# A change to a kernel

A Trainium2 kernel in raw Bass. Each change is traced through the code before it is run; then its result is given, and at the end why.

## The inputs

From the reference program:

~~~python
D_MODEL = 1024
BATCH = 1
SEQ = 256
DEPTH = 1
D_MIX = D_MODEL
D_MLSTM = D_MIX // 2
D_DIFF = D_MIX - D_MLSTM
ML_HEADS = 4
ML_HD = D_MLSTM // ML_HEADS
CONV_W = 4
CHUNK = 128
DA_HEADS = 4
DA_VD = D_DIFF // DA_HEADS
DA_QD = DA_VD // 2
Q_BLOCK = 128
REL_BUCKETS = 32
REL_MAX_DIST = 128
N_GROUPS = 4
EXP_PER_GROUP = 8
N_EXPERTS = N_GROUPS * EXP_PER_GROUP
TOP_K_FINE = 2
D_FF_EXP = 512
EPS = 1e-6
SUBLN_EPS = 1e-5
IN_COLS = 3 * D_MLSTM + 3 * D_DIFF
DEPTH_2 = 2
SSD_D_INNER = D_MODEL
SSD_HEADDIM = 64
SSD_HEADS = SSD_D_INNER // SSD_HEADDIM
SSD_GROUPS = 2
SSD_HPG = SSD_HEADS // SSD_GROUPS
SSD_STATE = 128
SSD_CONV = 4
SSD_CHUNK = 128
SSD_CONV_DIM = SSD_D_INNER + 2 * SSD_GROUPS * SSD_STATE
RET_HEADS = 4
RET_QK_DIM = 128
RET_HEAD_V = D_MODEL // RET_HEADS
RET_CHUNK = 128
ROPE_BASE = 10000.0
ATT_Q_HEADS = 16
ATT_KV_HEADS = 2
ATT_GROUP = ATT_Q_HEADS // ATT_KV_HEADS
ATT_HEAD_DIM = D_MODEL // ATT_Q_HEADS
WINDOW = 128
ATT_BLOCK = 128
N_BRANCH = 3
D_FF = 2816
def setup_inputs(seed=0):
    out = dict(first_inputs(seed))
    for name, value in second_inputs(seed + 1).items():
        if name != "x":
            out[name + "_2"] = value
    return out
def setup_inputs(seed=0):
    import zlib
    import numpy as np
    out = dict(_drawn_inputs(seed))
    spreads = {}
    factors = {'b_rg': 2.87, 'attn_sinks_2': 6.082}
    for name, (base, spread) in spreads.items():
        noise = np.random.default_rng([zlib.crc32(name.encode()), seed]).standard_normal(out[name].shape)
        drawn = base * np.exp(spread * noise) if base else spread * noise
        out[name] = __import__('jax').numpy.asarray(drawn.astype(out[name].dtype))
    for name, factor in factors.items():
        out[name] = (out[name] * factor).astype(out[name].dtype)
    return out
~~~

## The kernel

This version passes the check below. Parts that the changes do not touch are left out, as marked.

~~~python
from contextlib import ExitStack, contextmanager
import math
import concourse.bass as bass
import numpy as np
from concourse import mybir
P = 128
T = 256
TT = T // P
D = 1024
KT = D // P
UNIT = 2048
SLOTS = 6
# ... lines 13 to 15 left out
EXPERTS = 32
GROUPS = 4
PER_GROUP = 8
FE = 512
CAP = 32
PASSES = T // CAP
QUAD = 4
QUADS = EXPERTS // QUAD
# ... lines 24 to 59 left out
    out, at = {}, 0
# ... lines 61 to 70 left out
        assert name not in where, name
# ... lines 72 to 140 left out
MID_SPLIT = (("z.0", "xdt", "xbc.3"), ("z.1", "ro", "rkT.1"), ("z.2", "columns", "dt"), ("z.3", "xdt", "z.0"),
# ... lines 142 to 190 left out
        (b, use), (of, held_use) = self.where[job], self.where[held]
# ... lines 192 to 194 left out
class Units:
    def __init__(self, landed_sems, parts_sem, units, slots, base, parts_base, B, l=None):
        self.landed_sems, self.parts_sem, self.base, self.B, self.l = landed_sems, parts_sem, base, B, l
        self.parts_base, self.slots = parts_base, slots
        self.names = [n for n, _ in units]
        self.ends = dict(units)
        self.index = {n: i for i, n in enumerate(self.names)}
# ... lines 202 to 204 left out
    def slot(self, name):
        return self.slots[self.index[name]]
# ... lines 207 to 209 left out
        return max(j for j, of in enumerate(self.slots) if of == s)
    def landed(self, name):
# ... lines 212 to 216 left out
    def given_back(self, name):
        if self.ends[name] is not None:
            return self.B.filled(self.ends[name])
        n = self.parts_base + self.part[name] + 1
        return self.parts_sem, (n if self.l is None else self.l * len(self.part) + n)
# ... lines 222 to 227 left out
class Flags:
    def __init__(self, make, prefix, per, l=None, before={}):
        self.make, self.prefix, self.per, self.l, self.before = make, prefix, per, l, before
        self.sems, self.raised, self.asked = {}, {}, {}
    def sem(self, name):
        if name not in self.sems:
            self.sems[name] = self.make(f"{self.prefix}{name}")
        return self.sems[name]
    def __getitem__(self, name):
        self.raised[name] = self.raised.get(name, 0) + 1
        return self.sem(name)
    def at(self, name, k=1):
        self.asked[name] = max(k, self.asked.get(name, 0))
        n = k + self.before.get(name, 0)
        assert n > 0, name
        return self.sem(name), (n if self.l is None else self.l * self.per.get(name, 1) + n)
# ... lines 244 to 248 left out
class Progress:
# ... lines 250 to 256 left out
    def sem(self, name):
        if name not in self.loads:
            self.loads[name] = self.make(name)
        return self.loads[name]
    def __getitem__(self, name):
        engine = self.where[name][0]
        self.raised[engine].append(name)
        return self.sems[engine]
    def at(self, name, k=1):
        engine, counts = self.where[name]
        return self.sems[engine], counts[k - 1]
    def settle(self):
        for engine, names in self.flat.items():
            assert self.raised[engine] == names, (engine, self.raised[engine])
class Chain:
    def __init__(self, engine, sem, base=0, per=0, l=None):
        self.engine, self.sem, self.base, self.per, self.l, self.n = engine, sem, base, per, l, 0
    def __call__(self, ins):
        self.n += 1
        n = self.base + self.n
        ins.then_inc(self.sem, 1)
        self.engine.wait_ge(self.sem, n if self.l is None else self.l * self.per + n)
# ... lines 279 to 282 left out
def split(ap, n):
    return ap.rearrange("p (n b) -> p n b", n=n)
class Memory:
    def __init__(self, area):
        self.area, self.at, self.high = area, 0, 0
    def take(self, n):
        ap = self.area[:, self.at:self.at + n]
        self.at += n
        self.high = max(self.high, self.at)
        return ap
def square_sums(act, x, scratch, sums, flag):
    for t in range(TT):
        act.activation(scratch[:, t, :], x[:, t, :], ACT.Square, scale=D ** -0.5, accum_out=sums[:, t:t + 1]).then_inc(flag(), 1)
# ... lines 296 to 329 left out
def project_columns(pe, B, U, ps, ring, job, unit, moving, ready=None):
    B.claim(pe, job)
    pe.wait_ge(*U.landed(unit))
    w = ring[U.slot(unit)].rearrange("p (k n) -> p k n", k=KT)
# ... lines 334 to 340 left out
def project_rows(pe, B, U, ps, ring, jobs, units, held):
    for u, unit in enumerate(units):
        pe.wait_ge(*U.landed(unit))
        w = ring[U.slot(unit)].rearrange("p (k n) -> p k n", k=KT // 2)
        for t in range(TT):
            if u == 0:
                B.claim(pe, jobs[t])
            for k in range(KT // 2):
                kk = u * (KT // 2) + k
                mm = pe.matmul(ps[B.bank(jobs[t])][:], held[:, kk, t * P:(t + 1) * P], w[:, k, :],
                               start=kk == 0, stop=kk == KT - 1)
            if u == 1:
# ... lines 353 to 358 stand in the diff
            wait_too(i)
        before = U.before(i)
        if before is not None:
            sp.wait_ge(*U.given_back(U.names[before]))
        elif U.l is not None:
# ... lines 364 to 371 stand in the diff
    act.wait_ge(F.sem("const_in"), 16)
    def first_unit(name):
        home = HIGH_HOME[name]
        earlier = [n for n in FIRST_SPLIT[:FIRST_SPLIT.index(name)] if HIGH_HOME[n] == home]
        if earlier:
            act.wait_ge(*U.given_back(earlier[-1]))
        act.wait_ge(*U.landed(name))
        act.activation(m.high[home], m.ring[U.slot(name)], ACT.Copy).then_inc(F["unit_hi"], 1)
    def evict(job, dst):
        act.wait_ge(*B.filled(job))
# ... lines 382 to 450 left out
    act.wait_ge(*F.at("ym", 1))
# ... lines 452 to 454 left out
    act.wait_ge(*F.at("ym", 2))
# ... lines 456 to 465 left out
    act.activation(m.junk, m.x[:, 0, :], ACT.Square, scale=D ** -0.5, accum_out=m.ss[:, 0:1]).then_inc(F["n2.ss"], 1)
# ... lines 467 to 469 left out
    act.wait_ge(*F.at("n2.ss"))
    act.activation(m.junk, m.x[:, 1, :], ACT.Square, scale=D ** -0.5, accum_out=m.ss[:, 1:2]).then_inc(F["n2.ss"], 1)
    act.wait_ge(*F.at("lg_max"))
    for t in range(TT):
        act.activation(m.r.eg[:, t, :], m.r.lg[:, t, 0:4], ACT.Exp, bias=m.r.nmg[:, t:t + 1],
                       accum_out=m.r.sg[:, t:t + 1]).then_inc(F["lg_exp"], 1)
    act.wait_ge(*F.at("le_diff"))
    act.activation(m.r.e2, m.r.e2, ACT.Exp).then_inc(F["le_exp"], 1)
# ... lines 478 to 484 left out
def first_pool(pool, step, m, B, F):
    step(pool.memset(m.half, -0.5))
    pool.wait_ge(F.sem("const_in"), 16)
    for t in range(TT):
        pool.wait_ge(*F.at("n1.ss", t + 1))
# ... lines 490 to 494 left out
    for t in range(TT):
        pool.wait_ge(*F.at("n2.ss", t + 1))
        root_of_mean_of(pool, step, m, m.ss, t, F["n2.rstd"])
def first_vector(dve, step, m, ps, B, U, F, M):
    p = m.p
    dve.memset(m.cpad[:, :, 0:3], 0.0).then_inc(F["pad"], 1)
    dve.wait_ge(F.sem("x_in"), 16)
    for t in range(TT):
        dve.wait_ge(*F.at("n1.rstd", t + 1))
        dve.tensor_scalar(m.xn[:, t, :], m.x[:, t, :], m.ss[:, t:t + 1], None, ALU.mult).then_inc(F["n1.xn"], 1)
    def first_unit(name):
        slot = U.slot(name)
        dve.wait_ge(*F.at("unit_hi", FIRST_SPLIT.index(name) + 1))
        dve.tensor_tensor(m.ring_r[slot], m.ring[slot], m.high[HIGH_HOME[name]].bitcast(F32),
                          ALU.subtract).then_inc(F["unit_lo"], 1)
    dve.wait_ge(F.sem("const_in"), 16)
# ... lines 511 to 516 left out
    dve.wait_ge(F.sem("params"), 16)
# ... lines 518 to 522 left out
    dve.tensor_tensor(wroute, wroute, bc(p["g2"], [P, KT, 36]), ALU.mult).then_inc(F["wroute"], 1)
# ... lines 524 to 536 left out
    dve.wait_ge(*B.filled("gates"))
# ... lines 538 to 540 left out
    dve.tensor_scalar(frow[0:4, :], gate[32:36, 0:T], p["bf"][32:36, :], None, ALU.add).then_inc(B.free("gates"), 1)
    dve.wait_ge(*B.drained("gates"))
# ... lines 543 to 639 left out
    def gated(i):
        c = slice(2 * i, 2 * i + 2)
        dve.wait_ge(*B.drained(f"z.{i}"))
        dve.scalar_tensor_tensor(out=m.yT[:, c, :], in0=m.ez[:, c, :], scalar=1.0, in1=m.yT[:, c, :], op0=ALU.add,
                                 op1=ALU.mult).then_inc(F["ym"], 1)
# ... lines 645 to 678 left out
    def normal_rows(t):
        for n in range(2):
            dve.wait_ge(*B.drained(f"out.{n}.{t}"))
        dve.wait_ge(*F.at("n2.rstd", t + 1))
        dve.tensor_scalar(m.xn[:, t, :], m.x[:, t, :], m.ss[:, t:t + 1], None, ALU.mult).then_inc(F["n2.xn"], 1)
    normal_rows(0)
    dve.wait_ge(*F.at("n2.rstd", 2))
# ... lines 686 to 712 left out
def first_tensor(pe, m, ps, B, U, F):
    ident = m.c["ident"]
    ring = m.ring
    pe.wait_ge(F.sem("const_in"), 16)
    turn_rows(pe, B, [f"n1.{i}" for i in range(4)], ps, m.xn, ident, F, "n1")
    def first_unit(name, k):
        pe.wait_ge(*F.at("unit_lo", FIRST_SPLIT.index(name) + 1))
# ... lines 720 to 747 left out
    pe.wait_ge(F.sem("params"), 16)
# ... lines 749 to 768 left out
    mm.then_inc(B.full("gates"), 1)
# ... lines 770 to 891 left out
    def route(t):
        for k in range(KT):
            if k % 2 == 0:
                i = k // 2
                pe.wait_ge(*(F.at(("xcols", "xcols_act")[i % 2], i // 2 + 1) if t == 0 else B.drained(f"n2.{i}")))
# ... lines 897 to 915 left out
def spread_rows(pe, B, ps, job, rows, ident, n, first):
    B.claim(pe, job)
    for k in range(2):
        mm = pe.matmul(ps[B.bank(job)][:, k * T:(k + 1) * T], ident[0:n, first + k:first + k + 1].to_broadcast([n, P]),
                       rows[0:n, :], start=True, stop=True)
    mm.then_inc(B.full(job), 1)
def keep_clock(pe, m, bank, n):
    for _ in range(n):
        pe.matmul(bank[:, 0:T], m.c["ones"][:, 0:P], m.c["ones"], start=True, stop=True)
def route_tensor(pe, m, ps, B, F):
    keep_clock(pe, m, ps[B.bank("n2.2")], 11)
    pe.wait_ge(*F.at("chosen"))
    B.claim(pe, "rank")
    bank, chosen, before, ones = ps[B.bank("rank")], m.r.chosen, m.c["before"], m.c["ones"][:, 0:P]
    pe.matmul(bank[:, 0:32], before, chosen[:, 0, :], start=True, stop=True)
    pe.matmul(bank[:, 32:64], ones, chosen[:, 0, :], start=True, stop=False)
    pe.matmul(bank[:, 32:64], before, chosen[:, 1, :], start=False, stop=True)
    pe.matmul(bank[:, 64:96], ones, chosen[:, 0, :], start=True, stop=False)
    pe.matmul(bank[:, 64:96], ones, chosen[:, 1, :], start=False, stop=True).then_inc(B.full("rank"), 1)
    keep_clock(pe, m, ps[B.bank("n2.2")], 3)
def first_of(dve, step, values, best, prior, out, top):
    n = values.shape[2]
    step(dve.tensor_tensor(out, values, bc(best, [P, TT, n]), ALU.is_equal))
# ... lines 939 to 941 left out
def route_vector(dve, step, m, ps, B, F, M, meanwhile):
    r = m.r
    dve.wait_ge(*B.filled("route"))
    for t in range(TT):
        ins = dve.scalar_tensor_tensor(out=r.lg[:, t, :], in0=ps[B.bank("route")][:, t * 36:(t + 1) * 36],
                                       scalar=m.ss[:, t:t + 1], in1=m.p["broute"], op0=ALU.mult, op1=ALU.add)
    ins.then_inc(B.free("route"), 1)
    dve.wait_ge(*B.drained("route"))
    step(dve.tensor_reduce(r.best1, r.lg[:, :, 0:4], AX.X, ALU.max))
    dve.tensor_scalar(r.nmg, r.best1, -1.0, None, ALU.mult).then_inc(F["lg_max"], 1)
    first_of(dve, step, r.lg[:, :, 0:4], r.best1, m.c["prior4"], r.group, r.best)
    full = [P, TT, GROUPS, PER_GROUP]
    def by_group(rows):
        return rows.rearrange("p t (g j) -> p t g j", g=GROUPS)
    step(dve.tensor_tensor(r.by_group, by_group(r.lg[:, :, 4:36]), bc(r.group, full), ALU.mult))
    step(dve.tensor_reduce(r.le, r.by_group.rearrange("p t g j -> p t j g"), AX.X, ALU.add))
    step(dve.tensor_reduce(r.best1, r.le, AX.X, ALU.max))
    first_of(dve, step, r.le, r.best1, m.c["prior8"], r.hot1, r.best)
    step(dve.scalar_tensor_tensor(out=r.le, in0=r.hot1, scalar=NEG, in1=r.le, op0=ALU.mult, op1=ALU.add))
    step(dve.tensor_reduce(r.best2, r.le, AX.X, ALU.max))
    first_of(dve, step, r.le, r.best2, m.c["prior8"], r.hot2, r.best)
    step(dve.tensor_tensor(r.le, r.hot1, r.hot2, ALU.add))
    dve.tensor_tensor(by_group(r.chosen), bc(r.group, full), r.le.unsqueeze(2).to_broadcast(full),
                      ALU.mult).then_inc(F["chosen"], 1)
    meanwhile()
    dve.tensor_tensor(r.e2, r.best2, r.best1, ALU.subtract).then_inc(F["le_diff"], 1)
    step(dve.memset(r.ranks[:, :, PASSES * EXPERTS:], -1.0))
    dve.wait_ge(*F.at("chosen"))
    dve.wait_ge(*B.filled("rank"))
    bank = ps[B.bank("rank")]
    step(dve.scalar_tensor_tensor(out=r.rank, in0=bank[:, 0:64].rearrange("p (t e) -> p t e", t=TT), scalar=1.0,
                                  in1=r.chosen, op0=ALU.add, op1=ALU.mult))
    dve.tensor_reduce(r.most, bank[:, 64:96], AX.X, ALU.max).then_inc(B.free("rank"), 1)
    step(dve.tensor_scalar(r.ranks[:, :, 0:EXPERTS], r.rank, m.c["first"][:, 0:1], None, ALU.subtract))
    moe_select(dve, m, m.sel, 0).then_inc(M["sel"], 1)
    for t in range(TT):
        ins = dve.tensor_tensor(r.ranks[:, t, EXPERTS:PASSES * EXPERTS].rearrange("p (q e) -> p q e", q=PASSES - 1),
                                r.rank[:, t, :].unsqueeze(1).to_broadcast([P, PASSES - 1, EXPERTS]),
                                bc(m.c["first"][:, 1:], [P, PASSES - 1, EXPERTS]), ALU.subtract)
    step(ins)
    dve.wait_ge(*B.drained("rank"))
    step(dve.tensor_tensor(r.over, bc(r.most, [P, PASSES]), m.c["first"], ALU.is_ge))
    step(dve.tensor_reduce(r.passes, r.over, AX.X, ALU.add))
    dve.tensor_scalar(r.turns_i, r.passes, float(QUADS), None, ALU.mult).then_inc(F["passes"], 1)
    dve.wait_ge(*F.at("lg_exp", 2))
    dve.wait_ge(*F.at("le_exp"))
    step(dve.tensor_scalar(r.w1, r.e2, 1.0, None, ALU.add))
    step(dve.tensor_tensor(r.sg, r.sg, r.w1, ALU.mult))
    step(dve.reciprocal(r.w1, r.sg))
    step(dve.tensor_tensor(r.w2, r.e2, r.w1, ALU.mult))
    step(dve.tensor_tensor(r.hot1, r.hot1, bc(r.w1, [P, TT, PER_GROUP]), ALU.mult))
    step(dve.tensor_tensor(r.hot2, r.hot2, bc(r.w2, [P, TT, PER_GROUP]), ALU.mult))
    step(dve.tensor_tensor(r.hot1, r.hot1, r.hot2, ALU.add))
    step(dve.tensor_tensor(by_group(r.gates[:, :, 0:EXPERTS]), bc(r.group, full), r.hot1.unsqueeze(2).to_broadcast(full),
                           ALU.mult))
    raise_ahead(dve, M, "vector")
    for g in range(2):
        dve.wait_ge(M["gathered"], g + 1)
        gather_columns(dve, m, ps, g).then_inc(M["columns"], 1)
    for t in range(TT):
        ins = dve.tensor_copy(r.gates[:, t, EXPERTS:].rearrange("p (q e) -> p q e", q=PASSES - 1),
# ... lines 1003 to 1030 stand in the diff
    at = turn * QUAD
    cols = m.r.ranks[:, :, bass.ds(at, QUAD)]
    o = out.rearrange("p t (e s) -> p t e s", e=QUAD)
    for t in range(TT):
        ins = dve.tensor_tensor(o[:, t], m.c["slot"].rearrange("p (e s) -> p e s", e=QUAD),
                                bc(cols[:, t, :], [P, QUAD, CAP]), ALU.is_equal)
    return ins
AHEAD = {"vector": ("hidden",) + 3 * ("added",), "scalar": ("rows",), "tensor": ("turned", "hid_turned", "summed")}
def since(n):
    return n + 1
# ... lines 1041 to 1045 left out
def moe_vector(dve, m, ps, M):
    r = m.r
    turns = dve.value_load(r.turns_i[0:1, 0:1], min_val=QUADS, max_val=QUADS * PASSES)
    with dve.Fori(0, turns) as i:
# ... lines 1050 to 1054 left out
        for t in range(TT):
            o = m.selg[:, t].rearrange("p (e s) -> p e s", e=QUAD)
            ins = dve.tensor_tensor(o, o, bc(r.gates[:, t, bass.ds(i * QUAD, QUAD)], [P, QUAD, CAP]), ALU.mult)
        ins.then_inc(M["selg"], 1)
        dve.wait_ge(M["gate_silu"], i + 1)
        dve.wait_ge(M["used"], (i + 1) * LOADS + DOWN_UNIT)
        dve.wait_ge(M["hid_turned"], since(i))
        dve.tensor_tensor(m.hid, m.eg, ps[UP][:], ALU.mult).then_inc(M["hidden"], 1)
# ... lines 1063 to 1070 left out
    return turns
# ... lines 1072 to 1074 left out
def moe_scalar(act, m, ps, M):
    raise_ahead(act, M, "scalar")
    turns = act.value_load(m.r.turns_i[0:1, 0:1], min_val=QUADS, max_val=QUADS * PASSES)
    with act.Fori(0, turns) as i:
        act.wait_ge(M["used"], (i + 1) * LOADS + UP_UNIT)
        act.wait_ge(M["hidden"], since(i))
        act.activation(m.eg, ps[GATE][:], ACT.Silu).then_inc(M["gate_silu"], 1)
# ... lines 1082 to 1086 left out
        for n in range(2):
            act.wait_ge(M["used"], (i + 1) * LOADS + DOWN_UNIT + 4 * (n + 1))
            act.activation(m.ym[:, n * 512:(n + 1) * 512], ps[DOWN + n][:], ACT.Copy).then_inc(M["rows"], 1)
    return turns
# ... lines 1091 to 1098 left out
def moe_tensor(pe, m, ps, F, M, landed):
# ... lines 1100 to 1102 left out
    pe.wait_ge(*F.at("n2.xn", 2))
    moe_gather(pe, m, ps, M)
    pe.wait_ge(*F.at("passes"))
    turns = pe.value_load(m.r.turns_i[0:1, 0:1], min_val=QUADS, max_val=QUADS * PASSES)
    def unit(i, u):
        pe.wait_ge(landed[landing(u)], lands(i, u))
        return split(m.expert_slots[slot_of(u)], QUAD)
    def rows_of(e):
        return slice(e * CAP, (e + 1) * CAP)
    with pe.Fori(0, turns) as i:
        pe.wait_ge(M["hidden"], since(i))
        for first, bank in ((0, GATE), (UP_UNIT, UP)):
            for k in range(KT):
                if bank == GATE and k % 4 == 0:
                    pe.wait_ge(M["columns"], i * 2 + k // 4 + 1)
                w = unit(i, first + k)
                for e in range(QUAD):
                    mm = pe.matmul(ps[bank][rows_of(e), :], m.hc[:, k, rows_of(e)], w[:, e, :], start=k == 0,
                                   stop=k == KT - 1)
                mm.then_inc(M["used"], 1)
# ... lines 1123 to 1136 left out
        def sums(n):
            pe.wait_ge(M["rows"], since(i * 2 + n + 1))
            for t in range(TT):
                if n == 1:
                    pe.wait_ge(M["added"], added_since(i * 4 + t + 1))
                pe.matmul(ps[(SUM, TURN)[t]][:], m.selgT[:, t * P:(t + 1) * P], m.ym[:, n * 512:(n + 1) * 512],
                          start=True, stop=True).then_inc(M["summed"], 1)
        for n in range(2):
            for f in range(4):
                w = unit(i, DOWN_UNIT + n * 4 + f)
                for e in range(QUAD):
                    mm = pe.matmul(ps[DOWN + n][rows_of(e), :], m.hidT[:, f * P + e * CAP:f * P + (e + 1) * CAP],
                                   w[:, e, :], start=f == 0, stop=f == 3)
                mm.then_inc(M["used"], 1)
                if (n, f) == (1, 0):
                    sums(0)
        sums(1)
# ... lines 1154 to 1162 stand in the diff
            load(units[0], quad)
# ... lines 1164 to 1201 stand in the diff
    with sp.Fori(1, turns) as i:
        quad = i % QUADS
        for units in EXPERT_LOADS:
            load_when_read(i, units, bass.ds(quad, 1))
    return turns
BEFORE = {"f1": "f2", "mx": "f1", "f2": "mx"}
def passes_of(stationary, moving):
    return ((stationary[0], moving[0]), (stationary[0], moving[1]), (stationary[1], moving[0]))
def sofar(f, n):
    return n if f == "f2" else 0
def unit_hi(act, m, U, F, names, j, his):
    if j >= len(his):
        act.wait_ge(*U.given_back(names[j - len(his)]))
    act.wait_ge(*U.landed(names[j]))
    act.activation(his[j % len(his)], m.ring[U.slot(names[j])], ACT.Copy).then_inc(F["unit_hi"], 1)
def unit_lo(dve, m, U, F, f, names, j, his):
    slot = U.slot(names[j])
    dve.wait_ge(*F.at("unit_hi", SPLIT_BEFORE[f] + j + 1))
    dve.tensor_tensor(m.ring_r[slot], m.ring[slot], his[j % len(his)].bitcast(F32), ALU.subtract).then_inc(
        F["unit_lo"], 1)
def unit_parts(pe, m, U, F, f, names, j, his, k):
    pe.wait_ge(*F.at("unit_lo", SPLIT_BEFORE[f] + j + 1))
    return [v.rearrange("p (k n) -> p k n", k=k) for v in (his[j % len(his)], m.ring_r[U.slot(names[j])])]
# ... lines 1225 to 1249 left out
def whole_half(pe, B, U, ps, m, job, unit, t, ready=None, between=None):
    pe.wait_ge(*U.landed(unit))
    w = m.ring[U.slot(unit)].rearrange("p (k n) -> p k n", k=KT)
# ... lines 1253 to 1263 left out
def ffn_unit_names(f):
    return [n for n, _ in ffn_units(f)]
# ... lines 1266 to 1285 left out
def ffn_tensor(pe, m, ps, B, U, F, f):
    units = ffn_unit_names(f)
# ... lines 1288 to 1301 left out
    def out_matmuls(parts, kk, n, t):
        job = f"{f}.out.{n}.{t}"
        turns = passes_of([x[:, kk, t * P:(t + 1) * P] for x in (m.hid_r, m.hidlo_r)],
# ... lines 1305 to 1330 left out
def ffn_scalar(act, step, m, ps, B, U, F, f, gain, next_unit, next_columns):
    units = ffn_split_names(f)
# ... lines 1333 to 1354 left out
    if next_unit:
        for j in range(NEXT_UNITS[f]):
            act.wait_ge(*U.given_back(units[len(units) - NEXT_HOME[f] + j]))
# ... lines 1358 to 1381 left out
def bridge_scalar(act, m, ps, B, F, f, next_columns):
    for n, t in OUT_ORDER:
# ... lines 1384 to 1387 left out
        if n == 1:
# ... lines 1389 to 1391 left out
            act.activation(m.xn[:, t, :], m.x[:, t, :], ACT.Square, scale=D ** -0.5,
                           accum_out=m.ss[:, t:t + 1]).then_inc(F[f"{f}.ss"], 1)
def ffn_vector(dve, step, m, ps, B, U, F, f, gain, post, next_unit, next_columns, post_landed=None):
    units = ffn_split_names(f)
# ... lines 1396 to 1438 left out
def bridge_vector(dve, m, ps, B, F, f, post, weight, next_columns):
    def scaled(t):
        dve.wait_ge(*F.at(f"{f}.rstd", t + 1))
        dve.tensor_scalar(m.xn[:, t, :], m.x[:, t, :], m.ss[:, t:t + 1], None, ALU.mult).then_inc(F[f"{f}.xn"], 1)
# ... lines 1443 to 1462 left out
def bridge_pool(pool, step, m, F, f):
    for t in range(TT):
# ... lines 1465 to 1469 left out
        pool.wait_ge(*F.at(f"{f}.ss", t + 1))
# ... lines 1471 to 1483 left out
def mix_tensor(pe, m, ps, B, U, F):
    ident, ring = m.c["ident"], m.ring
# ... lines 1486 to 1499 left out
    def split_rows(jobs, f, units, j, his, held, ready=None):
# ... lines 1501 to 1731 left out
def mid_unit_scalar(act, m, B, U, F, j):
    name, _, read = MID_SPLIT[j]
    act.wait_ge(*B.filled(read))
    act.wait_ge(*U.landed(name))
    act.activation(m.mid_r[j], m.ring[U.slot(name)], ACT.Copy).then_inc(F["unit_hi"], 1)
# ... lines 1737 to 1744 left out
def mix_scalar(act, step, m, ps, B, U, F, next_unit, next_columns):
    lp = m.lp
    def unit(j):
# ... lines 1748 to 1822 left out
    act.activation(m.omean, m.ov, ACT.Copy, scale=-1.0 / T).then_inc(F["o_mean"], 1)
    step(act.activation(m.oshift, m.ov, ACT.Copy, scale=-T ** -1.5))
# ... lines 1825 to 1915 left out
    def end_unit(j):
# ... lines 1917 to 1919 left out
        act.wait_ge(*U.landed(END_SPLIT[j]))
        act.activation(m.ehi_r[j], m.ring[U.slot(END_SPLIT[j])], ACT.Copy).then_inc(F["unit_hi"], 1)
# ... lines 1922 to 1951 left out
    at = 2 * ((i + 2) % 4)
# ... lines 1953 to 1978 left out
def mix_vector(dve, step, m, ps, B, U, F, next_unit, next_columns):
    lp = m.lp
    def unit(j):
# ... lines 1982 to 2033 left out
    for at in (32, 64, 96):
# ... lines 2035 to 2187 left out
    dve.tensor_scalar(m.srs, ps[B.bank("ssum")][:, 0:T], 1.0 / D, EPS, ALU.mult, ALU.add).then_inc(B.free("ssum"), 1)
# ... lines 2189 to 2226 left out
    bridge_vector(dve, m, ps, B, F, "mx", m.post[:, 0:D], 1.0, next_columns)
    for j in range(NEXT_UNITS["mx"]):
        next_unit(j)
LAYER_PER = {f"{f}.{n}": k for f in ("f1", "mx", "f2")
             for n, k in (("ss", 2), ("rstd", 2), ("xn", 2), ("pss", 4), ("prstd", 2), ("x", 2))}
# ... lines 2232 to 2238 left out
LAYER_BEFORE = {f"f2.{n}": 2 for n in ("pss", "prstd", "x", "ss", "rstd", "xn")}
DVE_STEPS, ACT_STEPS, POOL_STEPS = 121, 3, 19
def lay_out(sb, both):
    m = type("Views", (), {})()
    m.x = sb("x", [P, TT, D], F32)[:]
    m.half = sb("minus_half", [P, 8], F32)[:]
    m.ss = sb("sums", [P, TT], F32)[:]
    m.pr = sb("post_roots", [P, TT], F32)[:]
    m.halves = split(sb("half_sums", [P, 2 * TT], F32)[:], 2)
    at, n = offsets(CONST)
    m.const = sb("const", [P, n], F32)
# ... lines 2250 to 2261 stand in the diff
                                sb_f32r("work_parts", 2 * FT * T + 2 * KT * T + HI_BUFFERS * UNIT))
    m.mh_r = rows_r.rearrange("p (t k n) -> p t k n", t=TT, k=KT)
    m.hT, m.hrows, m.hT_r = split(hT, KT), split(hT, TT), split(hT_r, KT)
    m.ring, m.ring_r = ([v[:, s * UNIT:(s + 1) * UNIT] for s in range(SLOTS)] for v in (ring, ring_r))
    S = Memory(area)
# ... lines 2267 to 2277 stand in the diff
    m.p = {k: m.first_area[:, o:o + w] for k, (o, w) in first.items()}
    m.gcols = m.p["g2"]
# ... lines 2280 to 2296 stand in the diff
    assert at >= first["wmq"][0] and low_at + 2 * UNIT <= W.at
    m.high = {"L": area_r[:, low_at:low_at + UNIT], "M": area_r[:, low_at + UNIT:low_at + 2 * UNIT],
              "P": area_r[:, at:at + n], "R": rows_r}
    m.xlo_first_r = split(rows_r, KT)
    m.yhi_first_r = m.hT_r
# ... lines 2302 to 2315 stand in the diff
    rows_low = [rest.take(T) for _ in range(3)]
    assert rest.at <= UNIT
    halves = [[split(slot[:, i * 1024:(i + 1) * 1024], 4) for i in range(2)] for slot in area_slots]
    (mq, mk), (qd, kd) = halves[1], halves[2]
    m.dp = [v.rearrange("p (c h k) -> p c h k", c=2, h=H1) for v in (area_slots[4][:, 0:1024], area_slots[3])]
    v, vd = halves[5]
    m.cols = {"mq": mq, "mk": mk, "qd": qd, "kd": kd, "v": v, "vd": vd}
    m.cv, m.ez = [split(W.take(4 * T), 4) for _ in range(2)]
    m.frow = rows_low + [W.take(T) for _ in range(3)]
    me = W.take(H1 * 3 * P)
    m.me = split(me, H1)
    m.gcol, m.em = W.take(16), W.take(8)
    m.daT = split(W.take(3 * 4 * P), 3)
    m.xT = split(area[:, W.at:W.at + KT * T], KT)
    hm, hsq, yd = [W.take(8 * P) for _ in range(3)]
    dsq = me[:, 0:8 * P]
    m.hm, m.hsq, m.ydh, m.dsqh = [split(v, 8) for v in (hm, hsq, yd, dsq)]
    m.yd, m.dsq = split(yd, TT), split(dsq, TT)
    yT = W.take(KT * T)
# ... lines 2335 to 2341 stand in the diff
    m.hid_r, m.hidlo_r, m.both_r = split(R.take(FT * T), FT), split(R.take(FT * T), FT), split(R.take(KT * 2 * T), KT)
    m.whi_r = [shared_r[0], shared_r[1], hT_r, shared_r[2]]
    W.at = R.at
    m.fe = [W.take(T) for _ in range(2)]
    m.hfull = split(W.take(KT * T), KT)
    assert W.at <= total - kept
    W = Memory(area)
    R = Memory(area_r)
    R.at = HI_BUFFERS * UNIT
    m.mhi_r = [shared_r[2], shared_r[0], shared_r[1]]
    m.mhlo_r = R.take(KT * T).rearrange("p (t k n) -> p t k n", t=TT, k=KT)
    m.sumlo_r = split(area_r[:, 2 * UNIT:3 * UNIT], KT)
    m.ylo_r = [split(area_r[:, i * UNIT:(i + 1) * UNIT], KT) for i in (0, 1)]
    m.ehi_r = [hT_r if i is None else area_r[:, i * UNIT:(i + 1) * UNIT] for i in END_HOME]
    rt, zT, xdt, _ = [W.take(KT * T) for _ in range(4)]
    al = W.take(ATT_H * 2 * P)
# ... lines 2358 to 2362 left out
    m.al = [split(early_scores, ATT_H), split(al, ATT_H)]
    m.rT = rt.rearrange("p (n h t) -> p n h t", n=2, h=RET_H)
    m.yret = split(rt, KT)
    rv = W.take(TT * D)
    m.rv, m.aq, m.osqh = split(rv, TT), split(rv, KT), split(rv, 8)
    m.wdt_r = [area_r[:, W.at + 1024 + i * P:W.at + 1024 + (i + 1) * P] for i in range(2)]
    rw = W.take(RET_H * 3 * P)
    m.rw, m.akv = split(rw, RET_H), rw[:, 0:512]
    conv = W.take(CONV_T * (T + 3) + CONV_T * T)
# ... lines 2372 to 2376 left out
    m.yhi_r = [split(area_r[:, turned_at + i * UNIT:turned_at + (i + 1) * UNIT], KT) for i in range(2)]
    homes = {"rT": area_r[:, 0:UNIT], "xdt": area_r[:, 2 * UNIT:3 * UNIT], "ro": area_r[:, 4 * UNIT:5 * UNIT],
             "rg": area_r[:, 5 * UNIT:6 * UNIT], "aq": area_r[:, 6 * UNIT:7 * UNIT],
             "sw": area_r[:, turned_at:turned_at + UNIT], "columns": hT_r}
    m.mid_r = [homes[home] for _, home, _ in MID_SPLIT]
    m.sg = m.xc[:, 4:12, :]
    m.zT = split(zT, KT)
    m.xdt, m.ysum = split(xdt, TT), split(xdt, KT)
    turned = W.take(KT * T)
# ... lines 2386 to 2390 left out
    m.dcol, m.acol, m.hbg = W.take(64), W.take(1), W.take(24)
    m.ov, m.omean, m.oshift = [W.take(8) for _ in range(3)]
    m.amax, m.asum, m.asink = W.take(32), W.take(32), W.take(32)
    assert W.at <= total - kept, (W.at, total - kept)
    return m
def build(nc, x, const, first, second, layer, post, post2, normf, w_first, w_experts, w_layers, out):
    with ExitStack() as ctx:
        def sb(name, shape, dt):
            return ctx.enter_context(nc.sbuf_tensor(name, shape, dt))
        def sem(name):
            return ctx.enter_context(nc.semaphore(name))
        @contextmanager
        def both(dt):
            with ExitStack() as own:
                yield lambda name, n: own.enter_context(nc.sbuf_tensor(name, [P, n], dt))[:]
        m = lay_out(sb, both)
        ps = [ctx.enter_context(nc.psum_tensor(f"bank{b}", [P, 512], F32)) for b in range(BANKS)]
        full = [sem(f"bank{b}_full") for b in range(BANKS)]
        free = [sem(f"bank{b}_read") for b in range(BANKS)]
        landed = [sem(f"slot{s}_landed") for s in range(SLOTS)]
        parts = sem("unit_parts_read")
        F = Progress(sem, FIRST_ORDER)
        B1 = Banks(full, free, FIRST_JOBS, [0] * BANKS)
        U1 = Units(landed, parts, FIRST_UNITS, FIRST_SLOTS, [0] * SLOTS, LAYER_PARTS, B1)
        M = {n: sem(f"moe_{n}") for n in ("sel", "selg", "gathered", "columns", "used", "gate_silu", "dve_step", "hidden",
                                          "turned", "selgT", "hid_turned", "hidT", "rows", "summed", "added")}
        gained = sem("gained_rows")
        flags = {}
        first_layer = Flags(lambda n: flags[n] if n in flags else flags.setdefault(n, sem(n)), "b_", {})
        steps = {n: sem(f"{n}_step") for n in ("pool", "act", "dve")}
        layer_loads, table_loads, post_loads, post2_loads = [sem(n) for n in ("layer_loads", "table_loads", "post_loads",
                                                                              "post2_loads")]
        experts_landed = [sem(f"expert_slot{u}_landed") for u in range(EXPERT_SLOTS)]
        def layer_parts(l):
            B = Banks(full, free, LAYER_JOBS, B1.after(), l)
            U = Units(landed, parts, LAYER_UNITS, LAYER_SLOTS, *U1.after(), B, l)
            G = Flags(lambda n: flags[n] if n in flags else flags.setdefault(n, sem(n)), "b_", LAYER_PER, l, LAYER_BEFORE)
            return B, U, G
        raised = [{} for _ in range(LAYERS)]
        def close(G):
            for n, k in G.raised.items():
                raised[G.l][n] = raised[G.l].get(n, 0) + k
        block = ctx.enter_context(nc.Block())
        @block.sync
# ... lines 2435 to 2448 stand in the diff
                close(G)
            G = layer_parts(LAYERS - 1)[2]
            sp.wait_ge(*G.at("f2.x", 2))
            sp.dma_start(out.rearrange("b (t p) d -> p (b t) d", p=P), m.x).then_inc(F.sem("x_in"), 16)
            sp.wait_ge(F.sem("x_in"), 32)
        @block.gpsimd
        def _(pool):
            first = Chain(pool, steps["pool"])
            first_pool(pool, first, m, B1, F)
            pool.wait_ge(*F.at("passes"))
            pool.dma_start(m.normf, normf.to_broadcast([P, D])).then_inc(table_loads, 16)
            pool.dma_start(m.layer_area, layer[0]).then_inc(layer_loads, 16)
            for t in range(TT):
                root, mean = m.ss[:, t:t + 1], m.pr[:, t:t + 1]
                pool.wait_ge(*first_layer.at("f2.pss", t + 1))
                root_of_mean_of(pool, first, m, m.ss, t, first_layer["f2.prstd"])
                pool.wait_ge(*first_layer.at("f2.prstd", t + 1))
                pool.wait_ge(*first_layer.at("f2.ss", t + 1))
                for _ in range(2):
                    first(pool.tensor_tensor(mean, mean, root, ALU.mult))
                root_of_mean_of(pool, first, m, m.pr, t, first_layer["f2.rstd"])
            pool.wait_ge(*first_layer.at("f2.x", 2))
            pool.dma_start(m.post, post[0].to_broadcast([P, 2 * D])).then_inc(post_loads, 16)
            pool.dma_start(m.second_area, second).then_inc(table_loads, 16)
            for l in range(LAYERS):
                B, U, G = layer_parts(l)
                def load_gain():
                    pool.dma_start(m.post2, post2[l].to_broadcast([P, D])).then_inc(post2_loads, 16)
                def load_next():
                    pool.dma_start(m.layer_area, layer[l + 1]).then_inc(layer_loads, 16)
                    pool.dma_start(m.post, post[l + 1].to_broadcast([P, 2 * D])).then_inc(post_loads, 16)
                step = Chain(pool, steps["pool"], first.n, POOL_STEPS, l)
                layer_pool(pool, m, B, G, step, load_gain, load_next)
                assert step.n == POOL_STEPS, step.n
# ... lines 2483 to 2485 left out
        @block.scalar
        def _(act):
            first = Chain(act, steps["act"])
            first_scalar(act, first, m, ps, B1, U1, F)
            act.wait_ge(*F.at("passes"))
            turns = moe_scalar(act, m, ps, M)
            for t in range(TT):
                act.wait_ge(M["added"], turns * 4 + 2 + t)
                act.activation(m.spare[t], m.x[:, t, :], ACT.Square, scale=D ** -0.5,
                               accum_out=m.ss[:, t:t + 1]).then_inc(first_layer["f2.pss"], 1)
                act.wait_ge(*first_layer.at("f2.pss", t + 1))
                act.wait_ge(gained, t + 1)
                act.activation(m.spare[t], m.xn[:, t, :], ACT.Square, scale=D ** -0.5,
                               accum_out=m.pr[:, t:t + 1]).then_inc(first_layer["f2.ss"], 1)
# ... lines 2500 to 2509 left out
            for l in range(LAYERS):
                B, U, G = layers[l]
                step = Chain(act, steps["act"], first.n, ACT_STEPS, l)
# ... lines 2513 to 2520 left out
                assert step.n == ACT_STEPS, step.n
            for _, _, G in layers:
                close(G)
        @block.vector
        def _(dve):
            first = Chain(dve, steps["dve"])
            first_vector(dve, first, m, ps, B1, U1, F, M)
            dve.wait_ge(*F.at("passes"))
            turns = moe_vector(dve, m, ps, M)
            dve.wait_ge(table_loads, 16)
            for t in range(TT):
                dve.wait_ge(M["added"], turns * 4 + 2 + t)
                dve.tensor_tensor(m.xn[:, t, :], m.x[:, t, :], m.normf, ALU.mult).then_inc(gained, 1)
# ... lines 2534 to 2541 left out
            for t in range(TT):
                dve.wait_ge(gained, t + 1)
                dve.wait_ge(*first_layer.at("f2.prstd", t + 1))
                dve.tensor_scalar(m.x[:, t, :], m.xn[:, t, :], m.ss[:, t:t + 1], None, ALU.mult).then_inc(first_layer["f2.x"], 1)
# ... lines 2546 to 2570 left out
        def _(pe):
# ... lines 2572 to 2596 left out
def on_few(v, at=0):
# ... lines 2598 to 2607 left out
def row_unit_pairs(w):
    return w.reshape(2, 4, P, w.shape[1] // 512, 512).transpose(3, 0, 2, 1, 4).reshape(-1, P, UNIT)
def deep_units(w):
    return w.reshape(-1, 2, P, D).transpose(0, 2, 1, 3).reshape(-1, P, UNIT)
# ... lines 2612 to 2615 left out
def kernel(**inputs):
    import concourse.bacc as bacc
    from concourse.bass_utils import run_bass_kernel_spmd as run
    a = {k: np.asarray(v) for k, v in inputs.items()}
# ... lines 2620 to 2622 left out
    arrays["const"] = pack(CONST, {
        "ident": ident, "mask": np.where(q[:, None] <= q[None, :], 0, NEG).astype(np.float32),
        "ones": np.ones((P, T), np.float32), "before": (q[:, None] < q[None, :]).astype(np.float32),
        "slot": rows(np.tile(np.arange(CAP, dtype=np.float32), QUAD)),
        "first": rows(1 + CAP * np.arange(PASSES, dtype=np.float32)),
# ... lines 2628 to 2631 left out
    wr = np.concatenate([a["w_rg"][0], a["w_re"][0].reshape(D, EXPERTS)], axis=1)
    wgate = np.zeros((12, P, GATE_ROWS), np.float32)
    wgate[:, :, 0:4], wgate[:, :, 32:36] = np.split(a["w_mgate"][0].reshape(12, P, 8), 2, axis=2)
    arrays["first"] = pack(FIRST, {
        "g2": cols(a["norm2_g"]),
# ... lines 2637 to 2642 left out
        "wmq": a["w_mq"][0].transpose(1, 0, 2).reshape(P, 512), "wmk": a["w_mk"][0].transpose(1, 0, 2).reshape(P, 512),
# ... lines 2644 to 2651 left out
    arrays["second"] = pack(SECOND, {
# ... lines 2653 to 2656 left out
    perm = np.arange(D).reshape(2, 8, ATT_D).transpose(1, 0, 2).ravel()
    layers, weights = [], []
    for l in range(LAYERS):
# ... lines 2660 to 2671 left out
        def gated(w_in):
            return column_units(w_in.reshape(D, 2, FT, P).transpose(0, 2, 1, 3).reshape(D, 2 * FF))
        branch = a["w_branch_2"][l]
        pairs = []
        for b in range(3):
            pairs += [column_units(gate[:, b * D:(b + 1) * D]), column_units(branch[b] if b < 2 else branch[b][perm])]
# ... lines 2678 to 2683 left out
    arrays["w_layers"] = np.stack(weights)
    gains = [np.concatenate([a["mix_post_g_2"][l], a["ffn1_post_g_2"][l]]) for l in range(LAYERS)]
    arrays["post"] = np.stack(gains + gains[-1:]).reshape(LAYERS + 1, 1, 2 * D)
    arrays["post2"] = a["ffn2_post_g_2"].reshape(LAYERS, 1, D)
    arrays["normf"] = a["normf_g"].reshape(1, D)
    c, v, z, qd, kd, vd = (a["w_in"][0][:, i * 512:(i + 1) * 512] for i in range(6))
    arrays["w_first"] = np.concatenate([column_units(w) for w in (c, v, qd, kd, vd, z)]
                                       + [row_unit_pairs(a["w_out"][0])[[0, 2, 1, 3]]], axis=0)
    up = [a[n][0].reshape(QUADS, QUAD, KT, P, FE).transpose(0, 2, 3, 1, 4).reshape(QUADS, KT, P, UNIT)
          for n in ("w_eg", "w_eu")]
# ... lines 2694 to 2700 stand in the diff
        v = np.ascontiguousarray(arrays[name])
        feed[f"in_{name}"] = v
        args.append(nc.dram_tensor(f"in_{name}", v.shape, mybir.dt.from_np(v.dtype), kind="ExternalInput").ap())
    args.append(nc.dram_tensor("out", (1, T, D), F32, kind="ExternalOutput").ap())
    build(nc, *args)
    return run(nc, [feed], core_ids=[0]).results[0]["out"]
~~~

## The check

Each version is built for the chip and then run in the instruction-level simulator with its race detector on. The run must end, and the outputs must be finite and agree with the reference within bounds. A version can fail by a data race, a semaphore race, a deadlock, NaN or inf, wrong values, a read of memory that it has not written, or a refusal by the build. The simulator fills memory that was never written with NaN and refuses most reads of bytes that still belong to an earlier tile.

## Change 1, to the kernel above

~~~diff
--- before.py
+++ after.py
@@ -353,6 +353,10 @@
                 mm.then_inc(B.full(jobs[t]), 1)
             elif t == TT - 1:
                 mm.then_inc(U.parts_sem, 1)
+def expert_load(sp, m, landed, experts, u, quad):
+    block = [u in units for units in BLOCKS].index(True)
+    at = BLOCKS[block].index(u) * UNIT
+    sp.dma_start(m.expert_slots[slot_of(u)], experts[quad, block, :, at:at + UNIT]).then_inc(landed[landing(u)], 16)
 def load_units(sp, U, ring, source, ring_read=None, after_first=None, wait_too=None):
     for i, name in enumerate(U.names):
         if wait_too:
@@ -364,8 +368,8 @@
             name_before = U.names[U.last(U.slots[i])]
             sp.wait_ge(*(U.given_back_by_layer_before(name_before) if U.ends[name_before] is None else ring_read))
         sp.dma_start(ring[U.slots[i]], source(i)).then_inc(U.landed_sems[U.slots[i]], 16)
-        if i == 2 and after_first is not None:
-            after_first()
+        if after_first is not None and i in after_first:
+            after_first[i]()
 def first_scalar(act, step, m, ps, B, U, F):
     act.wait_ge(F.sem("x_in"), 16)
     square_sums(act, m.x, m.xn, m.ss, lambda: F["n1.ss"])
@@ -1003,28 +1007,32 @@
                               r.gates[:, t, 0:EXPERTS].unsqueeze(1).to_broadcast([P, PASSES - 1, EXPERTS]))
     step(ins)
 GATE, UP, GATHER, TURN, SUM, DOWN = 0, 1, 2, 4, 5, 6
-EXPERT_SLOTS = 19
-SHARED_FROM = 2
+EXPERT_SLOTS = 22
+PAIRED_SLOTS = 20
+SECOND_IN = {12: 2, 13: 3}
 UP_UNIT, DOWN_UNIT, LOADS = KT, 2 * KT, 3 * KT
-TOGETHER = [(u, u + 1) for u in range(0, 16, 2)] + [(19, 20), (21, 22)]
-EXPERT_LOADS = sorted(TOGETHER + [(16,), (17,), (18,), (23,)])
-BLOCKS = TOGETHER + [(16, 17), (18, 23)]
+TOGETHER = [(u, u + 1) for u in range(0, 22, 2)]
+EXPERT_LOADS = sorted(TOGETHER + [(22,), (23,)])
+BLOCKS = TOGETHER + [(22, 23)]
 assert sorted(u for block in BLOCKS for u in block) == list(range(LOADS))
 def slot_of(u):
-    return u if u < EXPERT_SLOTS else u - EXPERT_SLOTS + SHARED_FROM
+    return SECOND_IN[u] if u in SECOND_IN else u if u < min(SECOND_IN) else u - len(SECOND_IN)
+def first_in(slot):
+    return [u for u in range(LOADS) if slot_of(u) == slot][0]
 def shared(u):
-    return SHARED_FROM <= slot_of(u) <= SHARED_FROM + LOADS - EXPERT_SLOTS
+    return slot_of(u) in SECOND_IN.values()
 def landing(u):
     slot = slot_of(u)
-    return slot - slot % 2 if slot < 16 else slot
+    return slot - slot % 2 if slot < PAIRED_SLOTS else slot
 def lands(turn, u):
-    if slot_of(u) >= 16:
+    if slot_of(u) >= PAIRED_SLOTS:
         return (turn + 1) * 16
-    return (turn * 2 + (3 if u >= EXPERT_SLOTS else 2) if shared(u) else turn + 2) * 16
+    return (turn * 2 + (3 if u in SECOND_IN else 2) if shared(u) else turn + 2) * 16
 def read_by(u):
-    if u >= EXPERT_SLOTS:
-        return LOADS + slot_of(u) + 1
-    return (u + EXPERT_SLOTS - SHARED_FROM if u in range(SHARED_FROM, SHARED_FROM + LOADS - EXPERT_SLOTS) else u) + 1
+    if u in SECOND_IN:
+        return LOADS + SECOND_IN[u] + 1
+    second = [v for v, slot in SECOND_IN.items() if slot == slot_of(u)]
+    return (second[0] if second else u) + 1
 def read_out(turn, units):
     return turn * LOADS + max(read_by(u) for u in units)
 def moe_select(dve, m, out, turn):
@@ -1154,9 +1162,7 @@
 def moe_loads(sp, m, B, U, F, M, landed, experts):
     sp.sem_inc(M["used"], LOADS)
     def load(u, quad):
-        block = [u in units for units in BLOCKS].index(True)
-        at = BLOCKS[block].index(u) * UNIT
-        sp.dma_start(m.expert_slots[slot_of(u)], experts[quad, block, :, at:at + UNIT]).then_inc(landed[landing(u)], 16)
+        expert_load(sp, m, landed, experts, u, quad)
     def load_when_read(turn, units, quad):
         sp.wait_ge(M["used"], read_out(turn, units))
         if len(units) == 1:
@@ -1164,38 +1170,39 @@
         else:
             sp.dma_start(m.expert_pairs[slot_of(units[0]) // 2], experts[quad, BLOCKS.index(units)]).then_inc(
                 landed[landing(units[0])], 16)
+    def fill(*slots):
+        for slot in slots:
+            load(first_in(slot), 0)
+    def fill_after(unit):
+        sp.wait_ge(*U.given_back(unit))
+        fill(U.slot(unit))
     sp.wait_ge(*B.filled("ds1.1.1"))
     sp.wait_ge(*B.filled("ms.3"))
-    for u in (6, 7, 8):
-        load(u, 0)
+    fill(6, 7, 8)
     sp.wait_ge(*B.filled("daT.2"))
-    for u in (9, 10):
-        load(u, 0)
+    fill(9, 10)
     sp.wait_ge(*B.filled("vdtok.1"))
-    load(11, 0)
-    def load_after(unit):
-        sp.wait_ge(*U.given_back(unit))
-        load(U.slot(unit), 0)
-    load_after("z.0")
+    fill(11)
+    fill_after("z.0")
     sp.wait_ge(*F.at("d_var"))
-    load(13, 0)
+    fill(13)
     sp.wait_ge(*B.filled("hT.1"))
-    load(14, 0)
-    load_after("z.1")
+    fill(14)
+    fill_after("z.1")
     sp.wait_ge(*F.at("ym", 2))
-    load(12, 0)
+    fill(12)
     sp.wait_ge(*B.filled("ydT.1"))
-    load(15, 0)
+    fill(15)
     sp.wait_ge(*F.at("y_lo", 3))
-    load(16, 0)
+    fill(16)
     for unit in OUT_SPLIT:
-        load_after(unit)
+        fill_after(unit)
         if unit == "out.1.0":
-            load(18, 0)
+            fill(21)
     sp.wait_ge(*B.filled("route"))
-    load(17, 0)
+    fill(17, 20)
     for units in EXPERT_LOADS:
-        if units[0] >= EXPERT_SLOTS:
+        if units[0] in SECOND_IN:
             load_when_read(0, units, 0)
     sp.wait_ge(*F.at("passes"))
     turns = sp.value_load(m.r.turns_i[0:1, 0:1], min_val=QUADS, max_val=QUADS * PASSES)
@@ -2250,12 +2257,13 @@
     m.c = {k: m.const[:, o:o + w] for k, (o, w) in at.items()}
     second, n_second = offsets(SECOND)
     layer, n_layer = offsets(LAYER)
-    kept = n_second + n_layer + 3 * D
-    total = 33684
+    kept = n_second
+    total, n_tail = 33064, 4704
     m.turns = sb("turns", [P, 1], I32)[:]
     with both(F32) as sb_f32:
         m.xn = split(sb_f32("rows", TT * D), TT)
         hT, ring, area = sb_f32("columns", KT * T), sb_f32("ring", SLOTS * UNIT), sb_f32("work", total)
+        tail = sb_f32("tail", n_tail)
     with both(F32R) as sb_f32r:
         rows_r = sb_f32r("rows_parts", TT * D)
         hT_r, ring_r, area_r = (sb_f32r("columns_parts", KT * T), sb_f32r("ring_parts", SLOTS * UNIT),
@@ -2267,11 +2275,12 @@
     S.at = total - kept
     m.second_area = S.take(n_second)
     m.s = {k: m.second_area[:, o:o + w] for k, (o, w) in second.items()}
+    S = Memory(tail)
+    S.at = n_tail - n_layer - 3 * D
     m.post, m.post2 = S.take(2 * D), S.take(D)
-    early_scores = area[:, S.at - 2 * D:S.at]
+    early_scores = tail[:, S.at - 2 * D:S.at]
     m.layer_area = S.take(n_layer)
     m.lp = {k: m.layer_area[:, o:o + w] for k, (o, w) in layer.items()}
-    m.normf = m.post2
     W = Memory(area)
     first, n_first = offsets(FIRST)
     m.first_area = W.take(n_first)
@@ -2280,17 +2289,26 @@
     r = m.r = type("Routing", (), {})()
     def t2(n):
         return split(W.take(TT * n), TT)
-    r.lg, r.eg, r.group, r.le, r.hot1, r.hot2 = t2(36), t2(4), t2(4), t2(8), t2(8), t2(8)
-    r.by_group = W.take(TT * 32).rearrange("p (t g j) -> p t g j", t=TT, g=GROUPS)
-    r.chosen, r.rank = t2(32), t2(32)
-    r.gates, r.ranks = t2(PASSES * EXPERTS), t2(PASSES * EXPERTS + QUAD)
-    r.best, r.best1, r.best2, r.nmg, r.sg, r.e2, r.w1, r.w2 = [W.take(2) for _ in range(8)]
-    r.most, r.passes, r.over = W.take(1), W.take(1), W.take(PASSES)
+    gates_at = first["wmq"][0]
+    r.gates = split(area[:, gates_at:gates_at + TT * PASSES * EXPERTS], TT)
+    assert TT * PASSES * EXPERTS == first["wmq"][1]
+    m.normf = area[:, gates_at - D:gates_at]
+    assert gates_at - D >= first["g2"][1]
+    r.ranks = t2(PASSES * EXPERTS + QUAD)
     r.turns_i = m.turns
     m_low_at = W.at
     m.sel, m.selg, m.selgT = t2(QUAD * CAP), t2(QUAD * CAP), W.take(T)
     m.hc = split(W.take(KT * P), KT)
     m.eg, m.hid, m.hidT, m.ym = W.take(FE), W.take(FE), W.take(4 * P), W.take(D)
+    C = Memory(m.ym)
+    def c2(n):
+        return split(C.take(TT * n), TT)
+    r.lg, r.eg, r.group, r.le, r.hot1, r.hot2 = c2(36), c2(4), c2(4), c2(8), c2(8), c2(8)
+    r.by_group = C.take(TT * 32).rearrange("p (t g j) -> p t g j", t=TT, g=GROUPS)
+    r.chosen, r.rank = c2(32), c2(32)
+    r.best, r.best1, r.best2, r.nmg, r.sg, r.e2, r.w1, r.w2 = [C.take(2) for _ in range(8)]
+    r.most, r.passes, r.over = C.take(1), C.take(1), C.take(PASSES)
+    assert C.at <= D
     low_at = m_low_at
     m.ylo_first_r = split(area_r[:, low_at:low_at + KT * T], KT)
     at, n = first["bias"][0] + first["bias"][1] - UNIT, UNIT
@@ -2302,14 +2320,16 @@
     dp1_at = W.at + 3 * UNIT
     m.high["D"] = area_r[:, dp1_at:dp1_at + UNIT]
     area_slots = [W.take(UNIT) for _ in range(SLOTS, 2 * SLOTS)]
-    late_slots = [area[:, W.at + i * UNIT:W.at + (i + 1) * UNIT] for i in range(5)]
-    m.expert_slots = m.ring + area_slots + late_slots + [hT, area[:, at:at + UNIT]]
+    late_slots = [area[:, W.at + i * UNIT:W.at + (i + 1) * UNIT] for i in range(6)]
+    tail_slots = [tail[:, i * UNIT:(i + 1) * UNIT] for i in range(2)]
+    m.expert_slots = m.ring + area_slots + late_slots + tail_slots + [hT, area[:, at:at + UNIT]]
     slots_at = W.at - SLOTS * UNIT
     m.expert_pairs = [ring[:, i * 2 * UNIT:(i + 1) * 2 * UNIT] for i in range(SLOTS // 2)] \
-        + [area[:, slots_at + i * 2 * UNIT:slots_at + (i + 1) * 2 * UNIT] for i in range(5)]
+        + [area[:, slots_at + i * 2 * UNIT:slots_at + (i + 1) * 2 * UNIT] for i in range(6)] + [tail[:, 0:2 * UNIT]]
     m.spare = [area_slots[2][:, i * D:(i + 1) * D] for i in range(TT)]
-    assert W.at + 5 * UNIT <= total - n_layer - D
-    m.junk = area[:, W.at + 5 * UNIT:W.at + 5 * UNIT + D]
+    assert W.at + 6 * UNIT <= total and 2 * UNIT <= n_tail - n_layer
+    in_first = W.at + 6 * UNIT
+    m.junk = area[:, in_first - D:in_first]
     rest = Memory(area_slots[0])
     m.cpad = split(rest.take(4 * (T + 3)), 4)
     m.lamj = rest.take(128)
@@ -2335,7 +2355,7 @@
     m.yT = split(yT, KT)
     m.vtok, m.vdtok = split(yd, TT), split(yT[:, 4 * T:], TT)
     m.dmax, m.dsum, m.den, m.hv, m.dv, m.lam = [W.take(n) for n in (16, 16, 8, 8, 8, 5)]
-    assert W.at <= total, W.at
+    assert W.at <= in_first - D, W.at
     W = Memory(area)
     R = Memory(area_r)
     shared_r = [R.take(UNIT) for _ in range(HI_BUFFERS)]
@@ -2435,14 +2455,18 @@
         def _(sp):
             sp.dma_start(m.x, x.rearrange("b (t p) d -> p (b t) d", p=P)).then_inc(F.sem("x_in"), 16)
             sp.dma_start(m.const[:], const).then_inc(F.sem("const_in"), 16)
+            def fill_free():
+                for slot in (18, 19):
+                    expert_load(sp, m, experts_landed, w_experts, first_in(slot), 0)
             load_units(sp, U1, m.ring, lambda i: w_first[i],
-                       after_first=lambda: sp.dma_start(m.first_area, first).then_inc(F.sem("params"), 16))
+                       after_first={2: lambda: sp.dma_start(m.first_area, first).then_inc(F.sem("params"), 16),
+                                    SLOTS - 1: fill_free})
             turns = moe_loads(sp, m, B1, U1, F, M, experts_landed, w_experts)
-            sp.wait_ge(M["used"], turns * LOADS + SHARED_FROM)
+            sp.wait_ge(M["used"], turns * LOADS + 2)
             sp.sem_inc(F.sem("const_in"), 1)
             def last_experts(i):
-                if i == SHARED_FROM:
-                    sp.wait_ge(M["used"], turns * LOADS + EXPERT_SLOTS + SLOTS - SHARED_FROM)
+                if i == min(SECOND_IN.values()):
+                    sp.wait_ge(M["used"], turns * LOADS + max(SECOND_IN) + 1)
             for l in range(LAYERS):
                 B, U, G = layer_parts(l)
                 load_units(sp, U, m.ring, lambda i: w_layers[l, i], G.at("f2.pss", 0), None, last_experts if l == 0 else None)
@@ -2694,7 +2718,7 @@
     down = a["w_ed"][0].reshape(QUADS, QUAD, 4, P, 2, 512).transpose(0, 4, 2, 3, 1, 5).reshape(QUADS, KT, P, UNIT)
     units = np.concatenate(up + [down], axis=1)
     arrays["w_experts"] = np.stack([np.concatenate([units[:, u] for u in block], axis=2) for block in BLOCKS], axis=1)
-    nc = bacc.Bacc("TRN2", target_bir_lowering=False, num_devices=1)
+    nc = bacc.Bacc("TRN2", target_bir_lowering=False, num_devices=1, dynamic_dma_scratch_size=1024)
     order = ("x", "const", "first", "second", "layer", "post", "post2", "normf", "w_first", "w_experts", "w_layers")
     feed, args = {}, []
     for name in order:
~~~

### Trace

1. The diff, in order.
- `expert_load` is lifted out of `moe_loads`.
- `load_units` takes a dict `after_first` keyed by unit index.
- Slot constants: 22 slots, 20 paired, units 12 and 13 second tenants of slots 2 and 3. `slot_of`, `lands`, `read_by` and `BLOCKS` follow.
- `moe_loads` fills by slot; old slot 18 becomes 21, old 17 becomes 20, and 17 to 19 are new.
- `lay_out`: `total` 33684 to 33064, new `tail` of 4704; `post`, `post2` and `layer_area` move there. `normf` and `r.gates` move into `first_area`, most routing rows into `m.ym`, and `junk` into slot 17.
- The sync block fills 18 and 19 after ring unit 5; thresholds for the first layer change.
- `dynamic_dma_scratch_size=1024`.

2. Is every slot filled once for turn 0? Units 0 to 11 give slots 0 to 11; 14 gives 12, 23 gives 21. Fills are 18, 19 (start), 6 to 11, z.0, 13, 14, z.1, 12, 15, 16, the OUT_SPLIT ring slots, 21, 17 and 20. z.0, z.1 and OUT_SPLIT fill ring slots through `U.slot(unit)`, as before. `first_in(slot)` gives unit 14 for slot 12 and 2 for slot 2, so second tenants are not picked. The new slots are all included.

3. Do the landing counts agree? Pair 18/19 shares `landed[18]`: two single loads make 32, and `lands(0, 20)` is (0+2)*16 = 32. In turn 1 one pair load makes 48 = (1+2)*16. Slots 2/3: 32 at first, pair (12,13) brings 48, and `lands(0,12)` = 3*16 = 48; turn 1 unit 2 asks for 64, unit 12 for 80. At turn 7 the asks are 256 and 272, matching 32 + 7*32 and 16 more. Slots 20 and 21 use (turn+1)*16 with one load per turn. A wait for all outstanding increments of a pair is the full multiple that the Trainium skill's DMA page asks for.

4. Can a load overwrite a unit still to be read? `used` starts at LOADS = 24. Turn 1 unit 2 has `read_by` 12+1 = 13 and unit 3 has 14, so the pair waits 1*24+14, which is after units 12 and 13 of turn 0. Pair (12,13) of turn i waits i*24+24+4, after units 2 and 3 of that turn. Pair (20,21) at turn 7 waits 168+22. PE increments in program order, which the TensorE page supports. No overwriting load is found.

5. Can those waits lock? SP waits at (12,13) in turn 0 before `passes`; PE needs units 0 to 3, filled earlier. In later turns, pairs 0 to 11 of turn i are issued before (12,13), so PE reaches unit 3; (14,15) and later loads of that turn come after it, and PE needs them later. `EXPERT_LOADS` sorted preserves this order. No cycle.

6. End of MoE: the last turn starts at `used` = turns*24. Ring slots 0 and 1 wait +2; from index 2 the wait is 13+1 = 14, past units 4 and 5 as well. Layer calls pass `None` for `after_first`, which the new test accepts.

7. Tail overlap: the assertion gives n_layer <= 608, so `layer_area` begins at 4704 - n_layer >= 4096, past both slots. The `layer[0]` load after `passes` is therefore clear of slots 18 and 19. `post` begins at 1632 - n_layer and does overlap them, but its load waits `f2.x` 2, which follows `gained`, which waits `added` at turns*4+2+t, and PE's last sums follow all its down matmuls. Closed.

8. Routing in `ym`: rows take 72+8+8+16*3+64+64+64+16+10 = 354 of 1024. `ym` starts 768+1024+1536 = 3328 above `low_at`, inside `high["M"]` (2048 to 4096). Could a split still be read there? `r.lg` is first written after `B.filled("route")`, and PE reached route after the out projections. Later, ACT writes `ym` after `used` LOADS+DOWN_UNIT+4; PE gets there through `hidden`, which DVE signals after `route_vector`, whose reads are awaited by `step`. PE's read of `chosen` precedes `rank` filled. Closed.

9. `normf` at [wmq-1024, wmq): the Pool load waits `passes`; `wroute` and `broute` readers precede it, and the assertion spares `g2`. ACT's loop waits `gained` 1 and 2 after DVE's two reads, before later ACT work shown for the layers. Lines 2500 to 2509 are left out.

10. `r.gates` at wmq, 512 columns, against slot 21 at `at` = end of `bias` - 2048. The printed assertion only says at >= wmq start; separation needs at >= wmq+512. The FIRST order and the width of `bias` are left out. The new equality with the width of `wmq` keeps gates off `wmk`, but does not bound `at`. An overlap is not shown; this stays open.

11. Slot 17 covers 10240 to 12288 above the late base. The takes there add to 2048+768+1536+24+1536+3072+2048+61 = 11093, at most 11264, so `junk` at 11264 is separate from them. `fill(17, 20)` waits route: both `junk` writes precede `n2.ss`, then rstd, `n2.xn` and PE. The `yT` tail is consumed before that. Pair view index 8 starts 4 slots past the late base, matching slots 16 and 17; index 9 is tail.

12. Space: growth is 4084 floats = 16336 bytes, against 15360 returned by scratch if its former size was the 16 KiB carveout on the SBUF page. Known floats: x 2048, smalls 17, rows 2048, columns 2048, ring 12288, work and tail 37768, sum 56217. `const` prints 776 plus about 12 for the two priors: 57005 = 228020 bytes. The limit is a little under 229376-1024 = 228352. Under 332 bytes remain before padding and unseen constants; tight, but not refused by the printed figures.

13. Is the small scratch enough for Pool's DMAs? The printed ones are 128-row copies, about 9 descriptors per side and engine. At 16 bytes, 1024 bytes per partition would hold 64 such entries in one engine's row, with two or three DMAs in flight. The skill does not give a minimum size.

14. Nothing printed fails. The riskiest new access is gates beside slot 21, which the hidden layout decides; next is the narrow space margin. The slot protocol closes through `read_by` and `lands`, and the tail reuse through the `f2.x` wait. The forecast is that the version runs correctly.

Verdict before the run: it passes the check (chance of passing: 73 in 100).

### Result

The version failed with a data race.

~~~text
RaceCondition: Single-core race (core 0)
WRITE(work) without proper synchronization with prior op WRITE(work) which is Activation instruction #82, but this WRITE is only synchronized with Activation instructions through #81. The current op is SDMA packets on HWDGE queue of SP (qSPDynamicHW) engines 0,1,2,3,4,5,6,7,8,9,10,11,12,13,14,15 (#39 on engine 0).
Prior Instruction I-1139 : ACT Activation wait:S[first_act]>=52 out=[dt.float32@work_set+32035:[[33064, 128], [1, 1024]], dt.float32@sums_set+1:[[2, 128], [1, 1]]] in=[dt.float32@x_set+1024:[[2048, 128], [1, 1024]], 0, 0.03125, 0] func=ActivationFunctionType.Square  update:S[first_act]++1
Current Instruction I-118 :  SP DMACopy wait:S[bank2_full]>=8 out=[dt.float32@work_set+31011:[[33064, 128], [1, 2048]]] in=[dt.float32@in_w_experts_set+4720640:[[4096, 128], [1, 2048]]] queue=qSPDynamicHW mode=Copy oob_is_err=True cce_op=AluOpType.bypass single_packet=False ant_dge_precooked=True  update:S[expert_slot16_landed]+=16
  Fil
~~~

## Trying a fix

The prior write is I-1139, ACT's `Square` of `m.x[:, 1, :]` into `m.junk`, columns 32035 to 33059 of `work`. The current write is SP's load I-118 into 31011 to 33059. It counts on `expert_slot16_landed`, which slot 17 shares, and its source offset, 9 * 524288 + 2048, is unit 19. The change placed `m.junk` at `in_first - D`, the upper half of slot 17. `fill(17, 20)` waits only `B.filled("route")`. The printed waits of PE's `route` concern columns, and `route_vector` applies `m.ss` after that bank is filled, so the second `n2.ss` may come later: step 11's chain does not hold. The repair must order slot 17 after `n2.ss` 2; a wait at the fill needs no space. The message's tail is cut. No other printed load covers `m.junk` this early.

~~~diff
--- before.py
+++ after.py
@@ -1201,4 +1201,5 @@
             fill(21)
     sp.wait_ge(*B.filled("route"))
+    sp.wait_ge(*F.at("n2.ss", 2))
     fill(17, 20)
     for units in EXPERT_LOADS:
~~~

`F.at("n2.ss", 2)` counts the completion of I-1139, so both writes of `m.junk` precede the load of slot 17. The `route` wait still covers `hT` and the tail of `yT`. ACT's second sum needs only `out` results, whose weights SP has already issued, so no cycle arises. No count or space changes. A second race could still be hidden, chiefly `r.gates` beside slot 21, whose place rests on left-out lines; that is the main doubt. Chance of passing: 82 in 100.

The patched version passed the check.

The run confirms that SP's load of slot 17 now follows the second `n2.ss`; the patched version was not run on a chip. The patch cures the race, but also holds back slot 20 in `hT`, which that Square does not touch; placing the wait between the two fills, with slot 20 filled first, would order only what the race needs. The forecast's "needs only `out` results" is false: ACT also waits `F.at("n2.ss")`. Its "no cycle" was a guess at left-out lines, borne out by the run.

## Why change 1 failed

The deciding rule, from the message and the code, is that a DMA into bytes that another engine wrote last needs a wait that covers that write. Before the change `junk` lay past the last expert slot, so no expert load could reach it and no such wait was needed.

A chip can be harmed (not run): the Trainium skill's overview calls unsynchronised access a real hazard, and a late Square would overwrite expert weights.

The trace in hindsight. Step 11 went wrong: "both `junk` writes precede `n2.ss`, then rstd, `n2.xn` and PE". It found the overlap of `junk` with slot 17 and placed it exactly, then closed it with a chain assumed to run before `route`. In the printed code PE waits `F.at("n2.xn", 2)` in `moe_tensor`, before `moe_gather`, and no printed wait of `route(t)` names it; part of `route` is left out, but the message shows that the load's wait on `route` did not cover the second Square.

Step 14's forecast rests on step 11 and falls with it.

Step 10 left `r.gates` beside slot 21 open; the patched version keeps that layout and passes, so it was no fault the check finds.

To carry over. When a scratch buffer is moved inside a DMA target, name the semaphore that its last access raises and confirm that the loading queue waits for that value, or for something that truly follows it; a consumer's wait on it helps only if the loading queue in turn waits for something ordered after that wait.
